# A change to a kernel

A Trainium2 kernel in raw Bass. Each change is traced through the code before it is run; then its result is given, and at the end why.

## The inputs

From the reference program:

~~~python
D_MODEL = 1024
BATCH = 1
SEQ = 256
DEPTH = 1
GLA_HEADS = 4
GLA_DK = 128
GLA_DV = 256
GLA_RANK = 16
GLA_TAU = 16.0
GLA_CHUNK = 64
GLA_QK = GLA_HEADS * GLA_DK
GLA_V = GLA_HEADS * GLA_DV
SGU_GROUPS = 8
SGU_CH = D_MODEL // SGU_GROUPS
SGU_W = SGU_GROUPS * SGU_CH
SGU_CHUNK = 128
PEER_HEADS = 8
PEER_NKEYS = 128
PEER_NEXP = PEER_NKEYS * PEER_NKEYS
PEER_DQ = 256
PEER_TOPK = 16
PEER_BLOCK = 128
EPS = 1e-6
IN_SIZES = (GLA_QK, GLA_QK, GLA_V, GLA_V, GLA_RANK, SGU_W, SGU_W, D_MODEL, D_MODEL)
IN_WIDTH = sum(IN_SIZES)
IN_SPLITS = [int(s) for s in np.cumsum(IN_SIZES)[:-1]]
DEPTH_2 = 2
GRID_W = 64
CTX_LEN = 256
ROPE_THETA = 10000.0
Q_BLOCK = 128
MLA_HEADS = 4
MLA_Q_RANK = 256
MLA_KV_RANK = 128
MLA_NOPE = 64
MLA_ROPE = 32
MLA_V = 64
DIFF_HEADS = 4
DIFF_QK = 32
DIFF_V = 2 * DIFF_QK
GQA_HEADS = 8
GQA_KV_HEADS = 2
GQA_DIM = 64
GQA_GROUP = GQA_HEADS // GQA_KV_HEADS
MIX_WIDTH = MLA_HEADS * MLA_V + DIFF_HEADS * DIFF_V + GQA_HEADS * GQA_DIM
def setup_inputs(seed=0):
    out = dict(first_inputs(seed))
    for name, value in second_inputs(seed + 1).items():
        if name != "x":
            out[name + "_2"] = value
    return out
def setup_inputs(seed=0):
    import zlib
    import numpy as np
    out = dict(_drawn_inputs(seed))
    spreads = {}
    factors = {'b_ada': 4.124,
     'norm1_w': 8.0,
     'w_alpha_up': 2.741,
     'b_alpha': 8.0,
     'gla_norm_w': 8.0,
     'sgu_ln_w': 8.0,
     'sgu_ln_b': 8.0,
     'sgu_b': 8.0,
     'norm2_w': 8.0,
     'peer_w_q': 8.0,
     'peer_keys1': 8.0,
     'peer_keys2': 8.0,
     'peer_down': 8.0,
     'peer_up': 8.0,
     'final_norm_w': 2.899,
     'g_attn_pre_2': 2.919,
     'g_mla_q_2': 8.0,
     'g_mla_kv_2': 6.572,
     'lambda_q2_2': 4.18,
     'lambda_k2_2': 7.059,
     'g_diff_sub_2': 24.616,
     'g_gqa_q_2': 8.0,
     'g_gqa_k_2': 8.0,
     'g_ffn_post_2': 2.893,
     'g_attn_post_2': 4.615,
     'lambda_q1_2': 8.0,
     'lambda_k1_2': 8.0}
    for name, (base, spread) in spreads.items():
        noise = np.random.default_rng([zlib.crc32(name.encode()), seed]).standard_normal(out[name].shape)
        drawn = base * np.exp(spread * noise) if base else spread * noise
        out[name] = __import__('jax').numpy.asarray(drawn.astype(out[name].dtype))
    for name, factor in factors.items():
        out[name] = (out[name] * factor).astype(out[name].dtype)
    return out
~~~

## The kernel

This version passes the check below. Parts that the changes do not touch are left out, as marked.

~~~python
from contextlib import ExitStack
import numpy as np
import concourse.bass as bass
from concourse import mybir
ALU = mybir.AluOpType
ACT = mybir.ActivationFunctionType
AX = mybir.AxisListType
F32 = mybir.dt.float32
F32R = mybir.dt.float32r
U32 = mybir.dt.uint32
P = 128
EPS = 1e-6
# ... lines 13 to 19 left out
NF = 22
LAG = 2
# ... lines 22 to 71 left out
STAGE = {
    "sil": "mod", "ada": "mod", "adt": "mod", "mods": "mod", "A1": "mod", "A2": "mod",
    "norm_a": "norm", "norm_b": "norm", "nT": "norm",
# ... lines 75 to 79 left out
    "pick": "topk", "selT": "topk",
    "oh": "gate", "g": "gate", "pe": "early", "pl": "peer", "pm": "peer", "pd": "peer", "pu": "peer", "peer_out": "peer",
}
def chunk_keys(step):
    kind, a = step[0], step[1:]
    halves = lambda *k, n=1024: [k + ((c * n, (c + 1) * n),) for c in range(2)]
    if kind == "ada":
# ... lines 87 to 95 left out
    if kind == "pd" or (kind == "pe" and a[1] == 0):
        return [("peer", a[0], (0, 1024))]
    if kind == "pu":
        return [("peer", a[0], (1024, 2048))]
# ... lines 100 to 106 left out
    if kind == "fy":
        return [("ffd", a[0], a[2], (0, 1024))]
    return []
def ada_steps(m, groups):
    out, before = [], None
    for g in groups:
        for c in range(4):
            out.append(("ada", m, g, c))
            if c == 0 and before is not None:
                out.append(("adt", m, before))
        before = g
    return out + [("adt", m, before)]
def qkv_steps(l, s, full):
    t = (l, s, "a")
    out = [("nT", t, i, k) for i in range(2) for k in range(2)]
    out += [("pj", l, s, 7)] + [("pj", l, s, 0)] * full + [("scl", l, s, "k")] + [("scl", l, s, "q")] * full
    out += [("pj", l, s, j) for j in ((4, 5, 6) if full else (6,))]
    out += [("lr1", l, s, "k"), ("lr2", l, s, "k", 0), ("lr2", l, s, "k", 1), ("kpe", l, s), ("gn", l, s)]
    out += [("tr", l, s, "ka", i) for i in range(2)] + [("pj", l, s, 3)]
    if full:
        out += [("lr1", l, s, "q"), ("lr2", l, s, "q", 0), ("lr2", l, s, "q", 1), ("qpe", l, s)]
    out += [("tr", l, s, n, i) for n in (("kk", "pg", "qa") if full else ("kk",)) for i in range(2)]
    out += [("pj", l, s, j) for j in ((1, 2) if full else (2,))]
    return out + [("rd", l, s)] + [("tr", l, s, "pd", i) for i in range(2)]
def make_units():
    out = [(1, h, i, u) for h in range(4) for i in range(2) for u in range(2)]
    return out + [(k, h, i, 1) for k, heads in ((0, 4), (2, 8)) for h in range(heads) for i in range(2)]
UNITS = make_units()
def head_of(n):
    return UNITS[n][1] + {1: 0, 0: 4, 2: 8}[UNITS[n][0]]
def attend_steps(l, s):
    out = []
    for n in range(48):
        out += [("as", l, s, n)] * (n < 40) + [("nm", l, s, n - 2)] * (2 <= n < 42)
        if 4 <= n < 44 and UNITS[n - 4][3]:
            out.append(("at", l, s, n - 4))
        if 6 <= n < 46 and UNITS[n - 6][2:] == (1, 1):
            out.append(("av", l, s, head_of(n - 6)))
        if 8 <= n < 48 and UNITS[n - 8][2:] == (1, 1) and UNITS[n - 8][0] != 1 and UNITS[n - 8][1] % 2:
            out.append(("ao", l, s, head_of(n - 8) // 2 - 2))
        out += [("df_a", l, s)] * (n == 24) + [("df_b", l, s)] * (n == 27) + [("dT", l, s)] * (n == 30)
    return out
def out_steps(l, s):
    return ([("gB", l, s, "a", h) for h in range(2)] + [("op", l, s, j) for j in range(4)] +
            [("an_a", l, s, "a"), ("an_b", l, s, "a")])
def pre_steps(l, s):
    t = (l, s, "f")
    out = [("norm_k", t), ("norm_b", t)] + [("nT", t, i, k) for i in range(2) for k in range(2)]
    return out + [("gB", l, s, "f", h) for h in range(2)]
def ffn_steps(l, s):
    out = []
    for j in range(NF + LAG):
        out += [("fh", l, s, j, n) for n in range(2)] * (j < NF) + [("fs", l, s, j)] * (j < NF)
        out += [("fy", l, s, j - LAG)] * (j >= LAG)
# ... lines 161 to 167 stand in the diff
    ta, tb = sum(ca), sum(cb)
    out, i, j, da, db = [], 0, 0, 0.0, 0.0
    while i < len(a) or j < len(b):
        if j == len(b) or (i < len(a) and da / ta <= db / tb):
            out.append(a[i])
            da += ca[i]
            i += 1
        else:
            out.append(b[j])
            db += cb[j]
            j += 1
    return out
# ... lines 180 to 186 stand in the diff
    mix = []
    for j in range(4):
        mix += [("v", j), ("decay", j)]
    mix += [("sv", 0), ("decay", 4), ("sv", 1), ("decay", 5), ("sv", 2), ("sv", 3)]
    mix += [("ktT", i) for i in range(2)] + [("su", 0), ("ln", 0)] + [("AT", i) for i in range(2)]
    mix += [("S", 0, 0), ("S", 0, 1), ("su", 1), ("ln", 1), ("S", 1, 0), ("S", 1, 1), ("su", 2), ("ln", 2)]
    mix += [("S", 2, 0), ("S", 2, 1), ("su", 3), ("ln", 3)]
    mix += [("o", i, j) for i in range(2) for j in range(2)] + [("on",), ("r", 0)]
    mix += [("sgu", i, j) for i in range(2) for j in range(2)]
    mix += [("r", j) for j in range(1, 4)] + [("ga", j) for j in range(4)] + [("gb", j) for j in range(4)]
    n = 0
    for k, step in enumerate(mix):
        plan.append(step)
        if step[0] in ("v", "sv", "su", "r", "ga", "gb"):
            n += 2
            while fill and n > 0:
                plan.append(fill.pop(0))
                n -= 1
    plan += fill + [("merge", 0), ("merge", 1)] + [("gB1", h) for h in range(2)]
    plan += [("mT", i, h) for i in range(2) for h in range(2)] + [("wout", j) for j in range(4)]
    def take(k):
        got, late[:] = late[:k], late[k:]
        return got
    early = [("pe", j, q) for j in range(NA) for q in range(4)]
    def soon(k, parts=4):
        got, early[:] = early[:k * parts], early[k * parts:]
        return got
    plan += [("top_in",), ("norm_a", "h2"), ("norm_b", "h2")]
    plan += [("nT", "h2", i, k) for i in range(2) for k in range(2)]
    for h in range(8):
        plan += [("wq", h)] + [("t16", h - 1, 0)] * (h > 0) + soon(1, 2) + [("t16", h - 1, 1)] * (h > 0) + soon(1, 2)
        plan += [("sc", h)]
    plan += soon(1) + [("t16", 7, 0)] + soon(1) + [("t16", 7, 1), ("IF",)]
    for i in range(2):
        plan += [("cand", i)] + soon(2)
        for q in range(4):
            plan += [("top2", i, q)] + soon(3 if q < 3 else 2)
        for q, tiles in enumerate((2, 2, 2, 2, 1, 1)):
            plan += [("pick", i, q)] + soon(tiles)
        plan += [("selT", i)]
    rest, n = len(early), 0
    plan += [("oh", 0), ("oh", 1), ("oh", 2)]
    for t in range(128):
        plan += [("g", t)] + [("oh", t + 3)] * (t + 3 < 128)
        while n < rest and (n + 1) * 128 <= (t + 1) * rest:
            plan += soon(1, 1)
            n += 1
    plan += [("pl", j) for j in range(2)] + take(4)
# ... lines 235 to 241 stand in the diff
    ctx += qkv_steps(0, 1, True)
# ... lines 243 to 249 stand in the diff
    plan += [("norm_k", (1, 0, "a")), ("norm_b", (1, 0, "a"))] + qkv_steps(1, 0, True) + attend_steps(1, 0)
    return plan + out_steps(1, 0) + pre_steps(1, 0) + ffn_steps(1, 0) + [("done",)]
PLAN = make_plan()
ORDER, CHUNKS = [], {}
for _step in PLAN:
    _keys = chunk_keys(_step)
    CHUNKS[_step] = list(range(len(ORDER), len(ORDER) + len(_keys)))
    ORDER += _keys
def program(nc, dram, out_d, xs_d, as_d, T):
    with ExitStack() as st:
        T.begin(nc, st)
        def sb(name, words, dt=F32, where=st):
            return where.enter_context(nc.sbuf_tensor(name, [P, words], dt))
        def v2(ap, a):
            return ap.rearrange("p (a b) -> p a b", a=a)
        RAW = sb("RAW", NRAW * 1024)
        SPL = sb("SPL", NSPL * 2048, F32R)
        HH, HL = sb("HH", 2048, F32R), sb("HL", 2048, F32R)
        WHL = sb("WHL", 3 * 512, F32R)
        CS = sb("CS", 48, F32R)
        cols, cons = sb("cols", NCOL), sb("cons", NCON)
        MOD, AB, ST = sb("MOD", 240), sb("AB", 176), sb("ST", 320)
        TMP = sb("TMP", 2816)
        R = sb("R", 28672)
        early = ExitStack()
        EXT = sb("EXT", 4096, where=early)
        early.close()
        HCH, HCL = sb("HCH", 2048, F32R), sb("HCL", 2048, F32R)
        bk = [st.enter_context(nc.psum_tensor(f"bk{i}", [P, 512], F32)) for i in range(8)]
        H = ((v2(HH[:, :], 8), v2(HL[:, :], 8)), (v2(HCH[:, :], 8), v2(HCL[:, :], 8)))
        col = {n: cols[:, o:o + w] for n, (o, w) in COLS.items()}
        con = {n: cons[:, o:o + w] for n, (o, w) in CONS.items()}
        ident, iota = con["ident"], con["iota"]
        def source(key):
            a = dram[key[0]]
            for k in key[1:-1]:
                a = a[k]
            lo, hi = key[-1]
# ... lines 288 to 297 left out
        def ps(*key):
            return bk[T.bank.get(key, 0)][:, :]
# ... lines 300 to 306 left out
        MODS = {("ada",): (CS[:, 0:16], 1, col["b_ada"], MOD[:, 0:48]),
                ("ada2", 0): (CS[:, 16:48], 2, col["b_ada2a"], MOD[:, 48:144]),
                ("ada2", 1): (CS[:, 16:48], 2, col["b_ada2b"], MOD[:, 144:240])}
# ... lines 310 to 314 left out
        mods = {}
        for l in range(2):
            for s in range(2):
                m = MOD[:, 48 + 96 * l + 48 * s:96 + 96 * l + 48 * s]
                n = 16 * (2 + 4 * l + 2 * s)
                mods[(l, s)] = dict(m=m, A=AB[:, n:n + 8], ga=AB[:, n + 8:n + 16], FA=AB[:, n + 16:n + 24],
# ... lines 321 to 354 left out
        for i in range(2):
            t = dict(cand=room(2048), tv=room(128), tp=room(128).bitcast(U32), gt=room(128))
            t["side"] = [dict(pu=room(128).bitcast(U32), pf=room(128), res=room(128), oh=room(2048)) for _ in range(2)]
# ... lines 358 to 422 left out
        def turned_after(l, s, n):
            if n == "pd":
                return T.at("pd", l, s) if s == 0 else T.at("out", ("pj", l, s, 2))
            if n == "qa":
                return T.at("qa", l, s) if s == 0 else T.at("out", ("lr2", l, s, "q", 1))
# ... lines 428 to 454 left out
        for l, s in ((0, 0), (0, 1), (1, 0), (1, 1)):
            m, q = mods[(l, s)], QS[(l, s)]
# ... lines 457 to 459 left out
        def ss_of(t):
            s = NORM[t]["s"]
            known = ("norm_k", t) in CHUNKS
            return stat(6 if known else 0, 2, s), stat(2, 2, s), stat(4, 2, s)
        hidden = {}
        for step in PLAN:
            if step[0] in ("pm", "pd", "fs"):
                hidden[step[1:] if step[0] == "fs" else ("peer",) + step[1:]] = len(hidden)
# ... lines 468 to 473 left out
        def hid_act(key):
            n = hidden[key]
            if key[0] == "peer":
# ... lines 477 to 490 left out
        def gpsimd_program(e):
# ... lines 492 to 532 left out
            def c_in():
                pool.wait_ge(T.at("mul", ("peer", 99)), T.at("saved"))
# ... lines 535 to 546 left out
            def scl(l, s, n):
                off = 56 if n == "k" else 62
                power(stat(off + 2, 2, s), stat(off, 2, s), 2, "scl", l, s, n)
# ... lines 550 to 552 left out
            def an_a(l, s, k):
# ... lines 554 to 556 left out
            steps = {"sil": sil, "norm_a": norm, "norm_k": norm, "mix_in": mix_in, "AT": at_, "ln": ln, "on": on,
                     "top_in": top_in, "c_in": c_in, "nT": nT, "scl": scl, "gn": gn,
                     "an_a": an_a, "df_a": df_a}
# ... lines 560 to 564 left out
        def scalar_program(e):
# ... lines 566 to 593 left out
            def ada(m, g, c):
                if c == 3:
                    key = ("ada", m, g)
# ... lines 597 to 602 left out
            def norm_a(t):
# ... lines 604 to 607 left out
            def nT(t, i, k):
# ... lines 609 to 611 left out
                if k == 0:
                    key = ("nT", t, i, 0)
                    act.wait_ge(T.at("full", key), {"h1": T.at("A1"), "h2": T.at("A2")}.get(t) or T.at("mods", t[0]))
# ... lines 615 to 683 left out
            def pick(i, q):
# ... lines 685 to 723 left out
            def pl(j):
                act.wait_ge(T.at("kept", j), T.at("full", ("g", 63)))
                hidden_free(("peer", j))
                e.dma_start(hid_act(("peer", j)), as_d[j]).then_inc(*T.up(f"d_again{j % 3}", 16, [("gelu", j)]))
            def pm(j):
                hidden_hi(("peer", j))
            def pd(j):
                key = ("peer", j)
                act.wait_ge(T.at("full", ("pd", j)))
                hidden_free(key)
                A(hid_act(key), ps("pd", j)[:, 0:256], ACT.Gelu, ("out", ("pd", j)), ("gelu", j))
                hidden_hi(key)
            def gB2_(h):
                act.wait_ge(T.at("mul", ("peer", 99)))
                spread(("gB2", h), gB2[:, h * 512:(h + 1) * 512])
            def lam():
# ... lines 740 to 762 left out
            def scl(l, s, n):
# ... lines 764 to 767 left out
            def lr1(l, s, n):
# ... lines 769 to 772 left out
                if n == "q":
                    act.wait_ge(T.at("full", ("lr2", l, s, "k", 1)))
                for k in range(kc):
                    A(aT3[:, k, :], ps(*key)[:, k * 256:(k + 1) * 256], ACT.Identity, ("out", key), scale=gcol[:, k:k + 1])
            def lr2(l, s, n, i):
                if n == "q":
                    key = ("lr2", l, s, n, i)
# ... lines 780 to 816 left out
            def an_a(l, s, k):
                q = QS[(l, s)]
                if k == "f":
                    act.wait_ge(T.at("out", ("fy", l, s, 2)))
                squares(v2(q["oY"], 2), stat(8, 2, s), q["junk"][:, 0:1024], ("an_s", l, s, k))
            def an_b(l, s, k):
# ... lines 823 to 832 left out
            def fo(l, s):
                for i in range(2):
                    key = ("fy", l, s, 2 * i + 1)
                    act.wait_ge(T.at("full", ("fy", l, s)))
                    A(v2(QS[(l, s)]["oY"], 2)[:, i, 512:1024], ps(*key), ACT.Copy, ("out", key))
            steps = {"sil": sil_, "ada": ada, "norm_a": norm_a, "nT": nT, "qk": qk, "decay": decay,
                     "v": project("v", vt, ACT.Copy), "sv": project("sv", sv, ACT.Gelu), "su": project("su", su, ACT.Gelu),
                     "r": gate_("r", ACT.Silu), "ga": gate_("ga", ACT.Sigmoid), "gb": gate_("gb", ACT.Sigmoid),
                     "ktT": ktT_, "AT": at_, "ln": ln, "o": o_, "gB1": gB1_, "mT": mT, "wq": wq, "sc": sc, "pick": pick,
                     "selT": selT, "g": g, "pe": pe_, "pl": pl, "pm": pm, "pd": pd, "gB2": gB2_, "lam": lam, "pj": pj, "scl": scl, "lr1": lr1,
                     "lr2": lr2, "tr": tr_, "as": as_, "at": at, "ao": ao, "dT": dT, "gB": gB, "op": op, "an_a": an_a,
                     "an_b": an_b, "fs": fs, "fo": fo}
# ... lines 845 to 854 left out
        def vector_program(e):
# ... lines 856 to 944 left out
            def mods_(l):
                dve.wait_ge(dve.own)
                for s in range(2):
                    m = mods[(l, s)]
# ... lines 949 to 951 left out
                    tt(m["gf"], m["m"][:, 40:48], col[f"fpost{l}"], ALU.mult, ("mods", l))
            def norm_a(t):
                dve.wait_ge(T.at("ss", t))
                mean_eps(ss_of(t)[0], D, "norm", t)
            def norm_k(t):
# ... lines 957 to 959 left out
            def norm_b(t):
# ... lines 961 to 968 left out
            def nT(t, i, k):
# ... lines 970 to 974 left out
                dve.wait_ge(T.at("full", key), {"h1": T.at("A1"), "h2": T.at("A2")}.get(t) or T.at("mods", t[0]))
# ... lines 976 to 1112 left out
            def pick(i, q):
                t, s = TOP[i], q % 2
                d, gt3, sm = t["side"][s], v2(t["gt"], 8), stat(40 + 8 * i, 8)
                oh = d["oh"].rearrange("p (n a) -> p n a", a=16)
                dve.wait_ge(dve.own)
                if q < 2:
                    if s == 0:
                        ts(d["pu"], t["tp"], 4, None, ALU.logical_shift_right, None)
                    else:
                        ts(d["pu"], t["tp"], 15, None, ALU.bitwise_and, None)
                    dve.wait_ge(dve.own)
                    cp(d["pf"], d["pu"])
                    dve.wait_ge(dve.own)
                    tt(oh, d["pf"].unsqueeze(2).to_broadcast([P, 128, 16]),
                       iota[:, 0:16].unsqueeze(1).to_broadcast([P, 128, 16]), ALU.is_equal)
                    if s == 0:
                        tv3 = v2(t["tv"], 8)
                        tt(gt3, tv3, tv3[:, :, 0:1].to_broadcast([P, 8, 16]), ALU.subtract, ("gt0", i))
                elif q < 4:
                    oh4 = d["oh"].rearrange("p (h k a) -> p h k a", h=8, k=16)
                    tt(oh4, oh4, I5f[:, i, s, :, :].unsqueeze(2).to_broadcast([P, 8, 16, 16]), ALU.mult)
                elif q == 4:
                    rsum(d["res"], oh, ALU.add)
                    dve.wait_ge(T.at("gt1", i))
                    rsum(sm, gt3, ALU.add)
                    dve.wait_ge(dve.own)
                    e.reciprocal(sm, sm).then_inc(*dve.up())
                    dve.wait_ge(dve.own)
                    tt(gt3, gt3, sm.unsqueeze(2).to_broadcast([P, 8, 16]), ALU.mult)
                else:
                    rsum(d["res"], oh, ALU.add, ("pick", i))
            def oh_(n):
                dve.wait_ge(T.at("selT", 0), T.at("selT", 1))
                if n >= 3:
                    dve.wait_ge(T.at("ohs", n - 3))
                for m in range(2):
                    s, t = (n % 3) * 512 + m * P, slice(2 * n + m, 2 * n + m + 1)
                    ts(TMP[:, s:s + P], iota, i1T[:, t], gateT[:, t], ALU.is_equal, ALU.mult)
                    ts(TMP[:, s + 256:s + 256 + P], iota, i2T[:, t], None, ALU.is_equal, None, ("one", n))
            def hidden_lo(key):
                hi, lo = hid(key)
                dve.wait_ge(T.at("hh", key))
                tt(lo, hid_act(key), hi.bitcast(F32), ALU.subtract, ("hl", key))
            def pd(j):
                key = ("peer", j)
# ... lines 1158 to 1164 stand in the diff
                dve.wait_ge(T.at("srow"))
                for l in range(2):
                    r = srow[:, 320 * l + 192:320 * l + 320].rearrange("p (a b c) -> p a b c", a=2, b=2)
                    pr = v2(lamp[:, 64 * l:64 * l + 64], 2)
                    tt(pr, r[:, :, 0, :], r[:, :, 1, :], ALU.mult)
                    dve.wait_ge(dve.own)
                    rsum(stat(16 + 4 * l, 2, 1), pr, ALU.add, ("lam0", l))
                for l in range(2):
                    e2, lm, g = stat(18 + 4 * l, 2, 1), lamc[:, l:l + 1], srow[:, 320 * l:320 * l + 64]
                    dve.wait_ge(T.at("lam1", l))
                    tt(lm, e2[:, 1:2], e2[:, 0:1], ALU.subtract)
                    dve.wait_ge(dve.own)
                    ts(lm, lm, LAM_INIT[l], None, ALU.subtract, None)
                    ts(g, g, 1.0 - LAM_INIT[l], None, ALU.mult, None, ("lam",))
            def peer_out():
                for c in range(4):
                    i, h = c // 2, c % 2
                    s, key = slice(h * 512, (h + 1) * 512), ("py", c)
                    dve.wait_ge(T.at("full", ("py",)), T.at("gB2", h), T.at("x3"), dve.own)
                    tt(yb[:, s], ps(*key), gB2[:, s], ALU.mult, ("out", key))
                    dve.wait_ge(dve.own)
                    tt(LX[0][:, i, s], LX[0][:, i, s], yb[:, s], ALU.add, ("x2", c))
            def scl(l, s, n):
                kc, src3 = low(l, s, n)[:2]
                w, off = kc * P, 56 if n == "k" else 62
                a, r, y = stat(off, 2, s), stat(off + 2, 2, s), stat(off + 4, 2, s)
                dve.wait_ge(T.at("sq", l, s, n))
                mean_eps(a, w, "scl", l, s, n)
                newton(r, y, a, "scl", l, s, n)
                for i in range(2):
                    dst = QS[(l, s)]["aT"][:, 512 + i * w:512 + (i + 1) * w] if n == "k" else src3[:, i, :]
                    ts(dst, src3[:, i, :], r[:, i:i + 1], None, ALU.mult, None, ("scl", l, s, n))
            def lr2(l, s, n, i):
                if n == "k":
                    key, q = ("lr2", l, s, n, i), QS[(l, s)]
                    kvp = ps(*key).rearrange("p (h d) -> p h d", h=4)
                    dve.wait_ge(T.at("full", key))
                    cp(q["KA4"][:, i, :, 0:64], kvp[:, :, 0:64])
                    cp(q["VV3"][:, i, 0:256].rearrange("p (h d) -> p h d", h=4), kvp[:, :, 64:128], ("out", key))
# ... lines 1204 to 1236 left out
            def qpe(l, s):
                if s == 0:
                    dve.wait_ge(T.at("out", ("lr2", l, s, "q", 1)))
                    rope(QS[(l, s)]["KA4"][:, :, :, 64:96], con["cosS"], con["sinS"], 4, 16, DS[s], ("qa", l, s))
            def rd(l, s):
                if s == 0:
                    dve.wait_ge(T.at("out", ("pj", l, s, 2)))
                    rope(QS[(l, s)]["PD3"].rearrange("p i (n d) -> p i n d", d=32), con["cosS"], con["sinS"], 16, 16,
                         DS[s], ("pd", l, s))
# ... lines 1246 to 1253 left out
            def nm(l, s, n):
# ... lines 1255 to 1258 left out
                if kind == 1 and u == 1:
                    dve.wait_ge(dve.own, T.at("lam"))
# ... lines 1261 to 1268 left out
                dve.wait_ge(T.at("turned", *key))
                tt(H[s][1][:, block_of(p), :], ps(*key)[:, 0:256], H[s][0][:, block_of(p), :].bitcast(F32), ALU.subtract,
                   ("out", key))
            def df_a(l, s):
                key, d, sq, sd = ("avd", l, s), QS[(l, s)]["Yd"], DS[s][:, 0:512], stat(136, 8, s)
                dve.wait_ge(T.at("full", key))
                cp(d, v2(ps(*key), 2), ("out", key))
                dve.wait_ge(dve.own)
                tt(v2(sq, 2), d, d, ALU.mult)
                dve.wait_ge(dve.own)
                rsum(sd, sq.rearrange("p (n d) -> p n d", d=64), ALU.add)
                dve.wait_ge(dve.own)
                mean_eps(sd, 64, "diff", l, s)
            def df_b(l, s):
                d = QS[(l, s)]["Yd"].rearrange("p i (h d) -> p (i h) d", d=64)
                sd, r, y = stat(136, 8, s), stat(144, 8, s), stat(152, 8, s)
                newton(r, y, sd, "diff", l, s)
                tt(d, d, r.unsqueeze(2).to_broadcast([P, 8, 64]), ALU.mult)
                dve.wait_ge(dve.own)
                tt(d, d, srow[:, 320 * l:320 * l + 64].unsqueeze(1).to_broadcast([P, 8, 64]), ALU.mult, ("yd", l, s))
            def dT(l, s):
                key = ("dT", l, s)
                dve.wait_ge(T.at("turned", *key))
                tt(H[s][1][:, 2:4, :], v2(ps(*key), 2), H[s][0][:, 2:4, :].bitcast(F32), ALU.subtract, ("out", key))
            def an_a(l, s, k):
                dve.wait_ge(T.at("an_s", l, s, k))
                mean_eps(stat(8, 2, s), D, "an", l, s, k)
            def an_b(l, s, k):
                q, a, r, y = QS[(l, s)], stat(8, 2, s), stat(10, 2, s), stat(12, 2, s)
                newton(r, y, a, "an", l, s, k)
                dve.wait_ge(T.at("gB", l, s, k, 1))
                for i in range(2):
                    yi = v2(q["oY"], 2)[:, i, :]
                    stt(yi, yi, r[:, i:i + 1], q["gB"], ALU.mult, ALU.mult)
                    dve.wait_ge(dve.own)
                    tt(LX[s][:, i, :], LX[s][:, i, :], yi, ALU.add, ("x3" if i else "x3a", l, s, k))
            def fs(l, s, j):
                key = (l, s, j)
# ... lines 1307 to 1313 stand in the diff
                    dve.wait_ge(T.at("full", ("fy", l, s)))
                    cp(v2(QS[(l, s)]["oY"], 2)[:, i, 0:512], ps(*key), ("out", key))
            steps = {"sil": sil_, "adt": adt, "A1": a1, "A2": a2, "mods": mods_, "norm_a": norm_a, "norm_k": norm_k,
# ... lines 1317 to 1323 stand in the diff
            for step in PLAN:
                if step[0] != "pe":
                    ahead = max([ahead] + [n + LEAD + 1 for n in CHUNKS[step]])
                elif step[2] == 2:
                    ahead = CHUNKS[("pe", step[1], 0)][0] + LEAD + 1
                while done < min(ahead, len(ORDER)):
                    split_lo(done)
                    done += 1
                dve.stage = STAGE.get(step[0], "layer")
                if step[0] in steps:
                    steps[step[0]](*step[1:])
        @block.tensor
        def tensor_program(e):
            pe = Engine(e, "pe", T)
            held, turn = {}, {}
            def take(key, rotation):
                n = turn.get(rotation, 0)
                turn[rotation] = n + 1
                b = rotation[n % len(rotation)]
                if b in held:
                    pe.wait_ge(T.at("out", held[b]))
                held[b], T.bank[key] = key, b
                return bk[b][:, :]
            def mm(out, lhsT, rhs, start, stop, *points):
                ins = e.matmul(out, lhsT, rhs, start=start, stop=stop, skip_group_check=True)
                if points:
                    ins.then_inc(*pe.up(*points))
            def blocks(b, srcs, rows, *points):
                for n, a in enumerate(srcs):
                    ins = e.transpose(b[0:rows, n * P:(n + 1) * P], a, ident)
                    if n == len(srcs) - 1:
                        ins.then_inc(*pe.up(*points))
            def tok(key, b, Hs, n):
                chunks = CHUNKS[key]
                for c, m in enumerate(chunks):
                    hi, lo = split(m)
                    pe.wait_ge(T.at("hi", m), T.at("lo", m))
                    w = (v2(hi, 4), v2(lo, 4))
                    for i in range(2):
                        for k in range(4):
                            hs = [h[:, 4 * c + k, i * P:(i + 1) * P] for h in Hs]
                            for q, (x, y) in enumerate(pairs(hs, [v[:, k, :] for v in w])):
                                last = i == 1 and k == 3 and q == 2
                                done = [("used", m)] + [("full", key)] * (c == 1)
                                mm(b[:, i * n:(i + 1) * n], x, y, c == 0 and i == 0 and k == 0 and q == 0,
                                   c == 1 and k == 3 and q == 2, *(done if last else ()))
            def feat(m, out, Hs, *points, ks=range(8)):
                hi, lo = split(m)
                pe.wait_ge(T.at("hi", m), T.at("lo", m))
                w = (v2(hi, 8), v2(lo, 8))
                for k in ks:
                    for q, (x, y) in enumerate(pairs([v[:, k, :] for v in w], [h[:, k, :] for h in Hs])):
                        last = k == 7 and q == 2
                        mm(out, x, y, k == 0 and q == 0, last, *((("used", m),) + points if last else ()))
            def spread(key, gcol, rotation):
                b = take(key, rotation)
                for k in range(4):
                    c = 4 * key[-1] + k
                    mm(b[:, k * P:(k + 1) * P], gcol[:, c:c + 1].to_broadcast([P, P]), ident, True, True,
                       *((("full", key),) if k == 3 else ()))
            def columns(key, src, rotation):
# ... lines 1385 to 1400 stand in the diff
                    for q, y in enumerate(split(n)):
                        last = k == 1 and q == 1
                        done = [("used", n)] + [("full", key)] * (c == 3)
                        mm(b[0:M, :], x, y[:, k * 512:(k + 1) * 512], c == 0 and k == 0 and q == 0, c == 3 and last,
                           *(done if last else ()))
# ... lines 1406 to 1412 stand in the diff
                       *((("full", key),) if n == 3 else ()))
            def nT(t, i, k):
                pe.wait_ge(T.at("xn", t, i), T.at("cons"))
                if t in ("h1", "h2"):
                    rotation = MIX
                else:
                    rotation = (PROJ if t[2] == "a" else REST)[t[:2]]
                columns(("nT", t, i, k), v2(NORM[t]["xn"], 2)[:, i, :], rotation)
            def alr():
                b = take(("alr",), MIX)
                pe.wait_ge(T.at("walr"), T.at("hT", "h1", 1))
                for k in range(8):
                    mm(b[0:16, 0:256], v2(walr, 8)[:, k, :], v2(ht, 8)[:, k, :], k == 0, k == 7,
                       *((("full", ("alr",)),) if k == 7 else ()))
            def qk(j):
                b = take(("qk", j), MIX)
                for n, m in enumerate(CHUNKS[("qk", j)]):
                    feat(m, b[:, n * 256:(n + 1) * 256], H[0], *((("full", ("qk", j)),) if n == 1 else ()))
            def z_():
                pe.wait_ge(T.at("wau"), T.at("out", ("alr",)))
                for j in range(2):
                    b = take(("z", j), MIX)
                    for i in range(2):
                        h = 2 * j + i
                        mm(b[:, i * 256:i * 256 + 256], wau[0:16, h * P:(h + 1) * P], alrT[0:16, :], True, True,
                           *((("full", ("z", j)),) if i == 1 else ()))
            def project(kind):
                def run(j):
                    key = (kind, j)
                    tok(key, take(key, MIX), H[0], 256)
                return run
            def ktT_(i):
                b = take(("ktT", i), MIX)
                pe.wait_ge(T.at("kt"))
                blocks(b, [kt[:, h * 256 + i * P:h * 256 + (i + 1) * P] for h in range(4)], P, ("full", ("ktT", i)))
            def at_(i):
                b = take(("AT", i), MIX)
                pe.wait_ge(T.at("qd"))
                for h in range(4):
# ... lines 1452 to 1454 left out
            def S_(c, j):
                b = take(("S", c, j), MIX)
# ... lines 1457 to 1462 left out
            def o_(i, j):
                key = ("o", i, j)
                b = take(key, MIX)
# ... lines 1466 to 1476 left out
            def sgu(i, j):
                key = ("sgu", i, j)
                b = take(key, MIX)
# ... lines 1480 to 1484 left out
            def gB1_(h):
                pe.wait_ge(T.at("A2"))
                spread(("gB1", h), MOD[:, 16:24], MIX)
            def mT(i, k):
                pe.wait_ge(T.at("m", i))
                columns(("mT", i, k), v2(o, 2)[:, i, :], MIX)
            def wout(j):
                pe.wait_ge(T.at("out", ("mT", 1, 1)))
                tok(("wout", j), take(("wout", j), MIX), H[0], 256)
            def wq(h):
                b = take(("wq", h), MIX)
# ... lines 1496 to 1498 left out
            def sc(h):
                key, q = ("sc", h), qh[h % 2]
                b = take(key, MIX)
# ... lines 1502 to 1506 left out
            def selT(i):
                key, t = ("selT", i), TOP[i]
                b = take(key, MIX)
                pe.wait_ge(T.at("pick", i))
                blocks(b, [t["gt"], t["side"][0]["res"], t["side"][1]["res"]], P, ("full", key))
            def g(n):
                key = ("g", n // 2)
                b = ps(*key) if n % 2 else take(key, GATE)
# ... lines 1515 to 1521 left out
            def second_product(key, m, banks, first, last, *points):
                hi, lo = split(m)
                pe.wait_ge(T.at("hh", key), T.at("hl", key), T.at("hi", m), T.at("lo", m))
                for i in range(2):
                    for h in range(2):
                        xs = [x[:, i * P:(i + 1) * P] for x in hid(key)]
                        ys = [y[:, h * 512:(h + 1) * 512] for y in (hi, lo)]
                        for q, (x, y) in enumerate(pairs(xs, ys)):
                            end = i == 1 and h == 1 and q == 2
                            mm(banks[2 * i + h], x, y, first and q == 0, last and q == 2,
                               *((("used", m), ("second", key)) + points if end else ()))
            def pe_(j, q):
                b = take(("pe", j), EARLY) if q == 0 else ps("pe", j)
                feat(CHUNKS[("pe", j, 0)][0], b[:, 0:256], H[0], ("full", ("pe", j)), ks=range(2 * q, 2 * q + 2))
            def pd(j):
                b = take(("pd", j), (4, 5))
                feat(CHUNKS[("pd", j)][0], b[:, 0:256], H[0], ("full", ("pd", j)))
            def pu(j):
                if j == 0:
                    for c in range(4):
                        take(("py", c), (c,))
                second_product(("peer", j), CHUNKS[("pu", j)][0], [ps("py", c) for c in range(4)], j == 0, j == P - 1,
                               *((("full", ("py",)),) if j == P - 1 else ()))
# ... lines 1545 to 1547 left out
            def pj(l, s, j):
                key = ("pj", l, s, j)
                b = take(key, PROJ[(l, s)])
                pe.wait_ge(T.at("hT", (l, s, "a"), 1))
                tok(key, b, H[s], 160 if j == 7 else 256)
            def lr1(l, s, n):
                kc, src3 = low(l, s, n)[:2]
                key, w = ("lr1", l, s, n), kc * P
                b = take(key, PROJ[(l, s)])
                pe.wait_ge(T.at("scl", l, s, n))
# ... lines 1558 to 1563 left out
            def lr2(l, s, n, i):
                kc, _, _, wb, w = low(l, s, n)
                key = ("lr2", l, s, n, i)
                aT3 = v2(QS[(l, s)]["aT"][:, 0:kc * 256], kc)
                b = take(key, PROJ[(l, s)])
# ... lines 1569 to 1572 left out
            def tr_(l, s, n, i):
                key = ("tr", l, s, n, i)
                srcs, rows, _ = turned(l, s, n, i)
                b = take(key, PROJ[(l, s)])
                pe.wait_ge(turned_after(l, s, n))
                blocks(b, srcs, rows, ("full", key))
            def as_(l, s, n):
                key, (qa, ks) = ("as", l, s, n), score_in(l, s, n)
                b = take(key, SCORE[(l, s)])
                if n == 0:
                    for k in (0, 1)[s:]:
                        pe.wait_ge(*[T.at("out", ("tr", l, k, t, 1)) for t in ("ka", "kk", "pd")])
                    pe.wait_ge(*[T.at("out", ("tr", l, s, t, 1)) for t in ("pg", "qa", "pd")])
                for m, k in enumerate(ks):
                    mm(b[:, m * 256:(m + 1) * 256], qa, k, True, True, *((("full", key),) if m == len(ks) - 1 else ()))
            def at(l, s, n):
                key = ("at", l, s, n)
                b = take(key, SCORE[(l, s)])
                pe.wait_ge(T.at("nm", l, s, n))
                blocks(b, [QS[(l, s)]["PR"][n % 6][:, k * P:(k + 1) * P] for k in range(2 if s else 4)], P, ("full", key))
            def av(l, s, g):
                vals, pt, last = value_in(l, s, g), weights_t(l, s, g), 1 if s else 3
                if g == 0:
                    for k in (0, 1)[s:]:
                        pe.wait_ge(T.at("out", ("lr2", l, k, "k", 1)), T.at("out", ("pj", l, k, 6)),
# ... lines 1598 to 1600 left out
                if g < 4:
                    key = ("avd", l, s)
                    b = take(key, VALUE[(l, s)]) if g == 0 else ps(*key)
                    for i in range(2):
                        for k, v in enumerate(vals):
                            end = i == 1 and k == last
                            done = [("pv", l, s, g)] + [("full", key)] * (g == 3)
                            mm(b[:, i * 256 + 64 * g:i * 256 + 64 * g + 64], pt[:, k, i * P:(i + 1) * P], v, k == 0,
                               k == last, *(done if end else ()))
                    return
                key = ("av", l, s, g // 2 - 2)
                b = ps(*key) if g % 2 else take(key, VALUE[(l, s)])
                r = slice(64 * (g % 2), 64 * (g % 2) + 64)
                for k, v in enumerate(vals):
                    done = [("pv", l, s, g)] + [("full", key)] * (g % 2)
                    mm(b[r, 0:256], v, pt[:, k, :], k == 0, k == last, *(done if k == last else ()))
            def dT(l, s):
                key, d = ("dT", l, s), QS[(l, s)]["Yd"]
                b = take(key, SCORE[(l, s)])
                pe.wait_ge(T.at("yd", l, s))
                blocks(b, [d[:, i, k * P:(k + 1) * P] for k in range(2) for i in range(2)], P, ("full", key))
            def gB(l, s, k, h):
                pe.wait_ge(T.at("mods", l))
                spread(("gB", l, s, k, h), mods[(l, s)]["ga" if k == "a" else "gf"], REST[(l, s)])
            def op(l, s, j):
                b = take(("op", l, s, j), REST[(l, s)])
                pe.wait_ge(T.at("out", ("dT", l, s)), T.at("out", ("av", l, s, 5)))
                tok(("op", l, s, j), b, H[s], 256)
            def fh(l, s, j, n):
                key = ("fs", l, s, j)
                b = take(key, (4,)) if n == 0 else ps(*key)
# ... lines 1632 to 1634 left out
            def fy(l, s, j):
                if j == 0:
                    for c in range(4):
                        take(("fy", l, s, c), (c,))
                second_product((l, s, j), CHUNKS[("fy", l, s, j)][0], [ps("fy", l, s, c) for c in range(4)], j == 0,
                               j == NF - 1, *((("full", ("fy", l, s)),) if j == NF - 1 else ()))
            steps = {"ada": ada, "adt": adt, "nT": nT, "alr": alr, "qk": qk, "z": z_, "ktT": ktT_, "AT": at_, "S": S_,
                     "o": o_, "sgu": sgu, "gB1": gB1_, "mT": mT, "wout": wout, "wq": wq, "sc": sc, "selT": selT, "g": g,
                     "pe": pe_, "pd": pd, "pu": pu, "gB2": gB2_, "pj": pj, "lr1": lr1, "lr2": lr2, "tr": tr_, "as": as_, "at": at,
                     "av": av, "dT": dT, "gB": gB, "op": op, "fh": fh, "fy": fy}
# ... lines 1645 to 1668 left out
def kernel(**inputs):
# ... lines 1670 to 1695 left out
    ffn = np.concatenate([a["w_ffn_gate_2"].reshape(2, D, NF, 1, P), a["w_ffn_up_2"].reshape(2, D, NF, 1, P)],
                         axis=3).reshape(2, D, NF * 256)
    arrays = {
# ... lines 1699 to 1701 left out
        "ada": tiles(a["w_ada"][0], 512),
        "ada2": np.stack([tiles(a["w_ada_2"][l], 512) for l in range(2)]),
# ... lines 1704 to 1711 left out
        "peer": np.concatenate([e, u], axis=2),
# ... lines 1713 to 1720 left out
        "ffd": a["w_ffn_down_2"].reshape(2, NF, P, D),
# ... lines 1722 to 1738 left out
~~~

## The check

Each version is built for the chip and then run in the instruction-level simulator with its race detector on. The run must end, and the outputs must be finite and agree with the reference within bounds. A version can fail by a data race, a semaphore race, a deadlock, NaN or inf, wrong values, a read of memory that it has not written, or a refusal by the build. The simulator fills memory that was never written with NaN and refuses most reads of bytes that still belong to an earlier tile.

## Change 1, to the kernel above

~~~diff
--- before.py
+++ after.py
@@ -161,7 +161,7 @@
     return out + [("fo", l, s), ("an_a", l, s, "f"), ("an_b", l, s, "f")]
 COST = {"nT": 0.5, "pj": 5.8, "lr1": 0.6, "lr2": 1.0, "tr": 0.6, "as": 1.0, "at": 0.5, "av": 1.5,
         "gB": 0.6, "op": 5.8, "fh": 2.9, "fy": 2.8, "pd": 2.9, "pu": 2.8, "scl": 0.5, "gn": 2.0, "rd": 1.0,
-        "norm_a": 3.0, "norm_b": 4.0, "norm_k": 3.0, "an_a": 3.0, "an_b": 4.0, "peer_out": 3.0}
+        "norm_a": 3.0, "norm_b": 4.0, "norm_k": 3.0, "an_a": 3.0, "an_b": 4.0, "peer_out": 3.0, "ada": 0.9}
 def weave(a, b):
     cost = lambda steps: [COST.get(s[0], 0.3) for s in steps]
     ca, cb = cost(a), cost(b)
@@ -180,7 +180,7 @@
 def make_plan():
     first, l0, l1 = ("ada",), ("ada2", 0), ("ada2", 1)
     fill = ada_steps(first, range(4, 12)) + [("A2",)]
-    late = ada_steps(l0, range(12)) + [("mods", 0)] + ada_steps(l1, range(12)) + [("mods", 1)]
+    late, last = ada_steps(l0, range(12)) + [("mods", 0)], ada_steps(l1, range(12)) + [("mods", 1)]
     plan = [("sil",), ("norm_a", "h1"), ("norm_b", "h1")] + ada_steps(first, range(4)) + [("A1",), ("mix_in",)]
     plan += [("nT", "h1", i, k) for i in range(2) for k in range(2)] + [("alr",)]
     plan += [("qk", j) for j in range(4)] + [("z",)]
@@ -235,7 +235,7 @@
     peer = []
     for j in range(P + LAG):
         peer += [("pl", j + 2)] * (j + 2 < NA) + [("pm", j)] * (j < NA) + [("pd", j)] * (NA <= j < P)
-        peer += [("pu", j - LAG)] * (j >= LAG) + take(2 if j % 8 < 2 else 1)
+        peer += [("pu", j - LAG)] * (j >= LAG) + take(j % 3 > 0)
     cut = peer.index(("pd", 100))
     assert not late
     ctx = [("c_in",), ("gB2", 0), ("gB2", 1), ("lam",), ("norm_a", (0, 1, "a")), ("norm_b", (0, 1, "a"))]
@@ -243,7 +243,8 @@
     plan += peer[:cut] + weave(peer[cut:], ctx)
     chain = [("peer_out",), ("norm_a", "fin"), ("norm_b", "fin"), ("norm_a", (0, 0, "a")), ("norm_b", (0, 0, "a"))]
     plan += weave(chain + qkv_steps(0, 0, True), attend_steps(0, 1)) + attend_steps(0, 0)
-    plan += weave(out_steps(0, 0) + pre_steps(0, 0), out_steps(0, 1) + pre_steps(0, 1) + ffn_steps(0, 1))
+    side = weave(out_steps(0, 1) + pre_steps(0, 1) + ffn_steps(0, 1), last)
+    plan += weave(out_steps(0, 0) + pre_steps(0, 0), side)
     kv1 = [("norm_k", (1, 1, "a")), ("norm_b", (1, 1, "a"))] + qkv_steps(1, 1, False)
     ffn = ffn_steps(0, 0)
     plan += ffn[:24] + weave(ffn[24:], kv1)
@@ -1158,7 +1159,11 @@
                 a = hid_act(key)
                 dve.wait_ge(T.at("gelu", j), T.at("G", 63))
                 tt(a, a, gate(j), ALU.mult, ("mul", key))
-                hidden_lo(key)
+                if j < LAG:
+                    hidden_lo(key)
+            def pu(j):
+                if j + LAG < P:
+                    hidden_lo(("peer", j + LAG))
             def pm(j):
                 pd(j)
             def lam():
@@ -1307,7 +1312,11 @@
                 a = hid_act(key)
                 dve.wait_ge(T.at("silu", *key))
                 tt(a, a, ps("fs", *key)[:, 256:512], ALU.mult, ("mul", key), ("out", ("fs",) + key))
-                hidden_lo(key)
+                if j < LAG:
+                    hidden_lo(key)
+            def fy(l, s, j):
+                if j + LAG < NF:
+                    hidden_lo((l, s, j + LAG))
             def fo(l, s):
                 for i in range(2):
                     key = ("fy", l, s, 2 * i)
@@ -1317,7 +1326,7 @@
                      "norm_b": norm_b, "nT": nT, "alr": alr, "z": z_, "decay": decay, "S": S_, "ln": ln, "o": o_,
                      "on": on, "sgu": sgu, "r": gate_("r", o), "ga": gate_("ga", o), "gb": gate_("gb", su),
                      "merge": merge, "mT": mT, "wout": wout, "t16": t16, "IF": if_, "cand": cand, "top2": top2,
-                     "pick": pick, "oh": oh_, "pm": pm, "pd": pd, "lam": lam, "peer_out": peer_out, "scl": scl, "lr2": lr2,
+                     "pick": pick, "oh": oh_, "pm": pm, "pd": pd, "pu": pu, "fy": fy, "lam": lam, "peer_out": peer_out, "scl": scl, "lr2": lr2,
                      "kpe": kpe, "gn": gn, "qpe": qpe, "rd": rd, "as": as_, "nm": nm, "ao": ao, "df_a": df_a, "df_b": df_b, "dT": dT,
                      "an_a": an_a, "an_b": an_b, "fs": fs, "fo": fo}
             ahead = done = 0
@@ -1385,16 +1394,18 @@
                 b = take(key, rotation)
                 k0 = 4 * key[-1]
                 blocks(b, [src[:, (k0 + k) * P:(k0 + k + 1) * P] for k in range(4)], P, ("full", key))
-            MIX, MODB, GATE, EARLY = (0, 1, 2, 3, 4, 5), (6, 7), (2, 3, 4, 5), (6, 7)
+            MIX, GATE, EARLY = (0, 1, 2, 3, 4, 5), (2, 3, 4, 5), (6, 7)
             PROJ = {(0, 1): (6, 7), (0, 0): (5, 6, 7), (1, 0): (5, 6, 7), (1, 1): (5, 6, 7)}
             SCORE = {(0, 1): (0, 1, 2), (0, 0): (0, 1, 2, 3, 4, 5), (1, 0): (0, 1, 2, 3, 4, 5)}
             VALUE = {(0, 1): (3, 4), (0, 0): (6, 7), (1, 0): (6, 7)}
-            REST = {(0, 1): (0, 1, 2), (0, 0): (5, 6, 7), (1, 0): (5, 6, 7)}
+            REST = {(0, 1): (0, 1, 2), (0, 0): (5, 6), (1, 0): (5, 6, 7)}
+            ROWS = {("ada",): (6, 7), ("ada2", 0): (6, 7), ("ada2", 1): (7,)}
+            TURNED = {("ada",): (6, 7), ("ada2", 0): (6, 7), ("ada2", 1): (5, 6)}
             def ada(m, g, c):
                 cs, ns = MODS[m][:2]
                 M, key = 2 * ns, ("ada", m, g)
                 n = CHUNKS[("ada", m, g, c)][0]
-                b = take(key, MODB) if c == 0 else ps(*key)
+                b = take(key, ROWS[m]) if c == 0 else ps(*key)
                 pe.wait_ge(T.at("cs"), T.at("hi", n), T.at("lo", n))
                 for k in range(2):
                     x = cs[:, (2 * c + k) * M:(2 * c + k + 1) * M]
@@ -1406,7 +1417,7 @@
             def adt(m, g):
                 ns, key = MODS[m][1], ("adt", m, g)
                 M, r = 2 * ns, row(m, g)
-                b = take(key, MODB)
+                b = take(key, TURNED[m])
                 pe.wait_ge(T.at("row", m, g), T.at("cons"))
                 for n in range(4):
                     mm(b[:, n * ns:(n + 1) * ns], r[0:M, n * P:(n + 1) * P], con["sel"][0:M, 0:ns], True, True,
~~~

### Trace

1. The hunks in order.
- `COST` gains `"ada": 0.9`, which only alters how `weave` merges lists.
- `late` now holds only `ada_steps(l0, range(12)) + [("mods", 0)]`. The l1 group becomes `last`.
- The peer loop takes `take(j % 3 > 0)`.
- `last` is woven into `out_steps(0, 1) + pre_steps(0, 1) + ffn_steps(0, 1)`.
- On the vector engine, `hidden_lo` moves out of `pd`/`pm` into a new `pu`, and out of `fs` into a new `fy`, for indices at or above LAG = 2.
- Both names are added to the vector `steps`.
- `MODB` goes; `ROWS` and `TURNED` choose banks for `ada` and `adt`; `REST[(0, 0)]` shrinks to (5, 6).

2. Does `late` run dry before `assert not late`? `ada_steps(l0, range(12))` gives 48 `ada` and 12 `adt`, plus one `mods`: 61. `take(4)` leaves 57. `late[:True]` is a one-element slice and `late[:False]` is empty. Over j = 0..129, 44 values are multiples of 3, so 86 takes occur. The 57th comes at j = 85 (56 by j = 84). The assert holds, and `("mods", 0)` lies before `("pd", 100)`, hence before `ctx`, whose `nT` waits for `T.at("mods", t[0])`.

3. Is `("mods", 1)` ahead of its readers? `last` is wholly inside `side`, which is wholly in the plan before `kv1`. Readers are `nT` of (1, 1, "a"), (1, 0, "a") and (1, 0, "f") and `gB(1, ...)`, all later. `MOD`, `AB`, `CS` and `cols` are allocated on the outer stack for the whole kernel. `mods_` starts with `dve.wait_ge(dve.own)`.

4. Are weights still matched with their chunks? `ORDER` and `CHUNKS` are built from `PLAN`, so the new positions carry their chunks along. The vector loop derives `ahead` from the same table. `weave` keeps each list's own order.

5. Is every peer hidden low half written exactly once? `pd(0)` and `pd(1)` call `hidden_lo` directly (via `pm`). `pu(0)` handles 2, `pu(60)` handles 62, `pu(125)` handles 127, and `pu(126)`, `pu(127)` do nothing. Each of 0..127 appears once. For the FFN, `fs` 0 and 1, then `fy(0)`..`fy(19)` give 2..21, with NF = 22. The step tuples `("pu", j)` and `("fy", l, s, j)` match the signatures.

6. Could the later position deadlock? In iteration j the order is `pm`/`pd(j)`, then `pu(j-2)`. So the vector engine computes `hl(j)` at `pu(j-2)`, while the tensor engine needs `hl(j)` at `pu(j)`. At j = 2, `pu(0)` needs `hl(0)`, issued in `pd(0)`. At j = 64, `pu(62)` needs `hl(62)`, issued at `pu(60)`. At j = 129, `pu(127)` needs `hl(127)`, issued at `pu(125)`. The product never depends on a low half issued in its own or a later step.

7. Does `split_lo` ahead of `hidden_lo` close a cycle? Before `pu(j-2)` the vector loop splits up to its chunk plus LEAD. A reused split slot has to wait for a `("used", m)` point. With slots exceeding the lead, such an m is below the chunk of `pu(j-2)`, and those products need at most `hl(j-3)`, already issued. LEAD, NSPL and the body of `split_lo` are left out; the printed order gives no cycle. In the FFN, `fh`, `fs(j)`, `fy(j-2)` have the same distance.

8. Does the delay break data order? `hidden_lo` waits for `T.at("hh", key)`. The scalar engine issues `hidden_hi(key)` in its `pm(j)`/`pd(j)` step, before its later steps, and does not depend on the vector's `pu(j-2)`. The input is `hid_act(key)`, produced by `("mul", key)`. Its overwriter passes `hidden_free`, whose body is left out. If that waits for `hl` or `second` of the old slot, then with three activation slots (`d_again{j%3}`), `pl(j+2)` reuses j-1, whose low half was issued at `pu(j-3)` in iteration j-1. That is before anything needing `pl(j+2)`, so no cycle follows. A tensor `second` point also implies `hl`, since `second_product` waits for it.

9. Banks in the peer phase. `py` holds 0..3, `pd` 4 and 5, `ada2` 0 uses (6, 7) through `ROWS` and `TURNED`, the same tuple and counter as `EARLY`. `ada(g)` and `adt(g-1)` alternate 6 and 7. The next `adt` is taken after only c = 0 of a group and lands on the other bank, so the open accumulation of `ada` over c = 0..3 is not displaced. `PROJ[(0, 1)] = (6, 7)` starts only after `cut`, with `late` exhausted at j = 85.

10. Banks for `ada2` 1. Side (0, 1) uses `REST` (0, 1, 2), `fh` 4, `fy` 0..3. The outer list uses `REST[(0, 0)]` = (5, 6) for `gB`, `op` and `nT`. `ada` owns bank 7 for c = 0..3, and no other step in that window takes 7. `adt` takes 5 or 6 in one step and shares the counter of (5, 6) with `REST`. Had REST stayed (5, 6, 7), `take` could wait on an unfinished `ada`; the change to (5, 6) closes that.

11. Entry into those banks: attention (0, 0) leaves 6, 7 with `av` and 0..5 with scores; `take` waits `T.at("out", held[b])`. Bank 7 between groups: `ada(g+1, c=0)` waits for `out` of `ada` g, which the scalar engine evacuates at c = 3, an earlier plan step. Two banks instead of three for `op` only lengthen waits, because each evacuation belongs to the step that filled the bank. The Trainium skill (PSUM) requires two engines kept apart by bank and quadrant; these waits do so.

12. Where does `row(m, g)` live? The scalar engine writes it at c = 3 and `adt` reads it. Its definition is left out, as are the layer scratch buffers `DS` and `junk`. Formerly the l1 groups finished before `ctx`: 4 + 100 + 26 takes by j = 99 cover 122 steps. So rows now coexist with layer scratch for the first time. No printed line shows an overlap, and no verdict can rest on it.

13. Stage labels: `pu` maps to "peer" like `pd`, `fy` defaults to "layer" like `fs`, so moved `hl` increments keep their stage. The "mod" stage already interleaved with others.

14. Weighing: the counts, bank sets and low-half coverage close. The riskiest new access is the bank-7 accumulation of `ada2` 1 amid layer work, closed by `ROWS`/`REST[(0, 0)]` being disjoint. The residual risk is the unseen row buffer. The forecast is a pass.

Verdict before the run: it passes the check (chance of passing: 77 in 100).

### Result

The version passed the check.

## Why change 1 passed

A near version deadlocked:

~~~text
DeadlockException: Deadlock detected!
simulate(): machine quiescent with 41 timeline(s) still parked — deadlock:
  core 0 I-10819: parked on SemWait { wait: SyncWait { sync_type: semaphore, id: 104, ant_name: Some("act_ring"), wait_mode: sem_ge_imm, wait_value: Some(470), wait_reg: None }, receive_overhead_ns: 7 }
  core 0 I-1464: parked on SemWait { wait: SyncWait { sync_type: semaphore, id: 104, ant_name: Some("act_ring"), wait_mode: sem_ge_imm, wait_value: Some(470), wait_reg: None }, receive_overhead_ns: 0 }
[cut]
~~~

From that version to this one:

~~~diff
--- before.py
+++ after.py
@@ -1395,14 +1395,16 @@
                 k0 = 4 * key[-1]
                 blocks(b, [src[:, (k0 + k) * P:(k0 + k + 1) * P] for k in range(4)], P, ("full", key))
-            MIX, MODB, GATE, EARLY = (0, 1, 2, 3, 4, 5), (6, 7), (2, 3, 4, 5), (6, 7)
+            MIX, GATE, EARLY = (0, 1, 2, 3, 4, 5), (2, 3, 4, 5), (6, 7)
             PROJ = {(0, 1): (6, 7), (0, 0): (5, 6, 7), (1, 0): (5, 6, 7), (1, 1): (5, 6, 7)}
             SCORE = {(0, 1): (0, 1, 2), (0, 0): (0, 1, 2, 3, 4, 5), (1, 0): (0, 1, 2, 3, 4, 5)}
             VALUE = {(0, 1): (3, 4), (0, 0): (6, 7), (1, 0): (6, 7)}
-            REST = {(0, 1): (0, 1, 2), (0, 0): (5, 6, 7), (1, 0): (5, 6, 7)}
+            REST = {(0, 1): (0, 1, 2), (0, 0): (5, 6), (1, 0): (5, 6, 7)}
+            ROWS = {("ada",): (6, 7), ("ada2", 0): (6, 7), ("ada2", 1): (7,)}
+            TURNED = {("ada",): (6, 7), ("ada2", 0): (6, 7), ("ada2", 1): (5, 6)}
             def ada(m, g, c):
                 cs, ns = MODS[m][:2]
                 M, key = 2 * ns, ("ada", m, g)
                 n = CHUNKS[("ada", m, g, c)][0]
-                b = take(key, MODB) if c == 0 else ps(*key)
+                b = take(key, ROWS[m]) if c == 0 else ps(*key)
                 pe.wait_ge(T.at("cs"), T.at("hi", n), T.at("lo", n))
                 for k in range(2):
@@ -1416,5 +1418,5 @@
                 ns, key = MODS[m][1], ("adt", m, g)
                 M, r = 2 * ns, row(m, g)
-                b = take(key, MODB)
+                b = take(key, TURNED[m])
                 pe.wait_ge(T.at("row", m, g), T.at("cons"))
                 for n in range(4):
~~~

The easiest place to break is the tensor queue where `last` is woven beside `out_steps(0, 0) + pre_steps(0, 0)`. An `ada` group takes its bank at `c == 0`, and only its `c == 3` step raises `("full", key)`, which the scalar evacuation at `if c == 3:` needs. Meanwhile `held[b]` keeps the bank, so any step between that takes it runs `pe.wait_ge(T.at("out", held[b]))` ahead of the matmuls that would satisfy the wait.

Here `ROWS` gives `("ada2", 1)` bank 7 only, `REST[(0, 0)]` is (5, 6), the side list uses 0 to 4, and `TURNED` puts `adt` on 5 or 6. Nothing in that window asks for bank 7 except the next group, after the previous `c == 3`.

The near version had `MODB` (6, 7) beside `REST[(0, 0)]` (5, 6, 7). These are separate counters over common banks, so a `gB`, `op` or `nT` could land on an open group's bank. The run went quiescent with 41 timelines parked. I-10819 and I-1464 wait for `act_ring` to reach 470, likely downstream of the stopped tensor queue; the message names neither the bank nor the first waiter. The rule comes from the code's `take` and in-order issue on one queue.

The trace in hindsight. The forecast was right. Step 10 decided it: it named bank 7 for `ada`, (5, 6) for the rest, and foresaw that with (5, 6, 7) `take` could wait on an unfinished `ada`. The near run bears this out. The recounts hold: 61 steps less 4 leave 57, the last taken at j = 85; the old schedule offered 130 takes for 122 steps. Steps 7, 8, 11 and 12 rest partly on left-out bodies (`split_lo`, `hidden_free`, the evacuations, `row`). For this schedule the pass settles in the checker the doubts about the row buffer, slot reuse and the delayed low halves; the chip was not run.

To carry over. When a multi-step accumulation is woven into other work on the same in-order queue, check that no step between its first and last matmul can take its bank. Separate rotation counters over overlapping bank tuples do not ensure that.
